# A change to a kernel

A Trainium2 kernel in raw Bass. Each change is traced through the code before it is run; then its result is given, and at the end why.

## The inputs

From the reference program:

~~~python
D_MODEL = 1024
BATCH = 1
SEQ = 256
DEPTH = 2
DEC_BATCH = 8
DEC_SEQ = 8
PAST_LEN = 1024
PAGE_SIZE = 128
D_MIX = D_MODEL
D_A = D_MIX // 2
H_A = 4
DV_A = D_A // H_A
DQK_A = DV_A // 2
D_B = D_MIX - D_A
H_B = 4
DK_B = D_B // H_B
DV_B = D_B // H_B
CONV_W = 4
CHUNK = 64
Q_BLOCK = 128
D_FF = 2816
N_EXPERTS = 8
TOP_K = 2
D_FF_E = 2816
ALPHA = (2 * DEPTH) ** 0.25
BETA_INIT = (8 * DEPTH) ** -0.25
LN_EPS = 1e-5
N_DENSE = (DEPTH + 1) // 2
N_MOE = DEPTH // 2
A_Q = 2 * H_A * DQK_A
A_K = 2 * H_A * DQK_A
A_V = H_A * DV_A
B_QKV = 3 * D_B
B_BETA = H_B
B_DECAY = H_B
B_GATE = D_B
D_IN = A_Q + A_K + A_V + B_QKV + B_BETA + B_DECAY + B_GATE
SPLIT_IDX = (A_Q, A_Q + A_K, A_Q + A_K + A_V, A_Q + A_K + A_V + B_QKV,
             A_Q + A_K + A_V + B_QKV + B_BETA, A_Q + A_K + A_V + B_QKV + B_BETA + B_DECAY)
kernel_name = 'hymba_diffattn_gdn_deepnorm_adaln_step'
~~~

The reference program's inputs, by name, type and shape:

~~~text
x_prompt: float32 [1, 256, 1024]
x_sample: float32 [8, 8, 1024]
cache_k: float32 [2, 80, 128, 4, 128]
cache_v: float32 [2, 80, 128, 4, 128]
state_conv: float32 [2, 8, 3, 1536]
state_delta: float32 [2, 8, 4, 128, 128]
page_table: int32 [8, 8]
c_prompt: float32 [1, 1024]
c_sample: float32 [8, 1024]
w_in: float32 [2, 1024, 3592]
w_out: float32 [2, 1024, 1024]
lam_params: float32 [2, 4, 64]
subln_a: float32 [2, 128]
conv_w: float32 [2, 4, 1536]
a_log: float32 [2, 4]
dt_bias: float32 [2, 4]
norm_b: float32 [2, 128]
ada_w: float32 [2, 1024, 6144]
ada_b: float32 [2, 6144]
ln1_g: float32 [2, 1024]
ln1_b: float32 [2, 1024]
ln2_g: float32 [2, 1024]
ln2_b: float32 [2, 1024]
dense_w_up: float32 [1, 1024, 5632]
dense_w_down: float32 [1, 2816, 1024]
moe_router: float32 [1, 1024, 8]
moe_router_b: float32 [1, 8]
moe_w_up: float32 [1, 8, 1024, 5632]
moe_w_down: float32 [1, 8, 2816, 1024]
~~~

## The kernel

This version passes the check below. Parts that the changes do not touch are left out, as marked.

~~~python
from contextlib import ExitStack
import math
import numpy as np
import concourse.bass as bass
from concourse import mybir
ALU = mybir.AluOpType
ACT = mybir.ActivationFunctionType
AX = mybir.AxisListType
F32 = mybir.dt.float32
I32 = mybir.dt.int32
P = 128
D = 1024
KT = D // P
SEQ = 256
NSEQ = 8
DSEQ = 8
NS = NSEQ * DSEQ
NTOK = SEQ + NS
DEPTH = 2
H = 4
DQK = 64
PAST = 1024
PAGE = 128
NPG = PAST // PAGE
NPOOL = 80
FF = 2816
FT = FF // P
NE = 8
CW = 4
D_IN = 3592
PB = 3 + SEQ + NSEQ * (3 + DSEQ) + 1
ALPHA = (2 * DEPTH) ** 0.25
LN_EPS = 1e-5
NEG = -1e30
LAM_INIT = [0.8 - 0.6 * math.exp(-0.3 * l) for l in range(DEPTH)]
SLOPE = [2.0 ** (-8.0 * (h + 1) / H) for h in range(H)]
LEVELS = [1, 2, 4, 8, 16, 32, 64]
TILES = [(0, 128), (128, 128), (256, 64)]
RING = 6
CH = 256
ADA_W = 2 * D
ADA_LATE = 2 * KT
WIN_COLS = [0, 256, 512, 768] + [1536 + 256 * j for j in range(6)] + [3080, 3336]
N_WIN = len(WIN_COLS)
N_VO = [6 + ADA_LATE + KT, 6 + ADA_LATE]
UP = FF // CH
DN_ROWS = [(0, 8), (8, 8), (16, 6)]
MLP_CH = 2 * UP + 4 * len(DN_ROWS)
MLP_POS = 36
POS_WIN = [KT, KT + N_WIN + N_VO[0] + MLP_POS]
POS_VO = [p + N_WIN for p in POS_WIN]
POS_MLP = [p + n for p, n in zip(POS_VO, N_VO)]
POS_ADA = [p + 2 for p in POS_VO]
POS_WO = [p + ADA_LATE for p in POS_ADA]
POS_NEXT = POS_WO[0] + 4
C_ID, C_TRI, C_TRIS, C_SAME, C_LEV = 0, 128, 256, 320, 384
C_SEQM = C_LEV + 7 * 128
C_LOW = C_SEQM + 8
C_ROW = C_LOW + 64
C_IOTA = C_ROW + 3
C_GRP = C_IOTA + NTOK
C_PAIR = C_GRP + 9
C_KQ = C_PAIR + 64
C_QV = C_KQ + 64
C_LIM = C_QV + 17
C_ADD = C_LIM + 9
NC = C_ADD + 9
# ... lines 68 to 76 stand in the diff
BGROUPS = [(512 * c, 512) for c in range(5)] + [(2560, 256)]
STAGES = [(0, 5, 6), (1, 4, 7), (2, 3)]
N_ST = len(STAGES)
ST_POS = [0, 108, 216]
XN = 512
BLOCKS = XN // P
LAYOUTS = [[((0, 224), (224, 32), (256, 32)), ((0, 320), (320, 32), (352, 32)),
            ((0, 224), (320, 128), (224, 96)), ((0, 320), (320, 96), (416, 96))],
           [((0, 200), (256, 64), (224, 32)), ((0, 320), (320, 64), (384, 32)), ((0, 224), (320, 128), (224, 96))],
           [((0, 96), (96, 96)), ((0, 128), (128, 128)), ((0, 224), (224, 160))]]
PARTS = [[(64, 2, 0, 0), (32, 4, 64, 64)], [(64, 2, 128, 0), (32, 4, 96, 64)]]
TALL = [[(0, 128, 0), (128, 96, 2)], [(0, 32, 0), (32, 128, 2)]]
SIDE = 36
def up_turn(x, j):
    return 6 * (j // 2) + j % 2 if x == 0 else 6 * (j // 4) + 2 + j % 4
def down_turn(x, d):
    return 72 + up_turn(x, d)
def columns(segments):
    return max(c0 + n for c0, n in segments)
def blocks_of(segments):
    return -(-columns(segments) // P)
def groups_of(n):
    return P // n if n in (32, 64) else 1
def row_pieces(c0, n):
    reach = {0: 128, 32: 32, 64: 64, 96: 32}
    out, at = [], 0
    while at < n:
        d = (c0 + at) % P
        m = min(reach[d], reach[at % P], n - at)
        out.append(((c0 + at) // P, d, at, m))
        at += m
    return out
def constant_tables():
    c = np.zeros((P, NC), np.float32)
    j, i = np.arange(P)[:, None], np.arange(P)[None, :]
    c[:, C_ID:C_ID + P] = j == i
    c[:, C_TRI:C_TRI + P] = j <= i
    js, is_ = j[:NS], i[:, :NS]
    c[:NS, C_TRIS:C_TRIS + NS] = (js <= is_) & (js // DSEQ == is_ // DSEQ)
    c[:NS, C_SAME:C_SAME + NS] = js // DSEQ == is_ // DSEQ
    for n, s in enumerate(LEVELS):
        c[:, C_LEV + n * P:C_LEV + (n + 1) * P] = (i // (2 * s) == j // (2 * s)) & (i % (2 * s) >= s) & (j % (2 * s) < s)
    c[:NS, C_SEQM:C_SEQM + 8] = np.arange(NS)[:, None] // DSEQ == np.arange(8)[None, :]
    e, f = np.arange(8)[:, None], np.arange(8)[None, :]
    c[:, C_LOW:C_LOW + 64] = (f < e).astype(np.float32).reshape(1, 64)
    row = np.arange(P)
    rh, ra, rm, rt = row // 32, (row // 16) % 2, (row // 8) % 2, row % 8
    c[:, C_ROW] = [SLOPE[h] for h in rh]
    c[:, C_ROW + 1] = rm == 0
    c[:, C_ROW + 2] = rm == 1
    c[:, C_GRP:C_GRP + 9] = (row % 32)[:, None] == np.arange(9)[None, :]
    for a in range(2):
        c[:, C_PAIR + 32 * a:C_PAIR + 32 * (a + 1)] = (ra == a)[:, None] & ((8 * rh + rt)[:, None] == np.arange(32)[None, :])
    c[:, C_KQ:C_KQ + 64] = (row % 32 < 16)[:, None] & ((32 * ((row // 8) % 2) + 8 * rh + rt)[:, None] == np.arange(64)[None, :])
    c[:, C_IOTA:C_IOTA + NTOK] = np.arange(1, NTOK + 1)[None, :]
    limits = [(0, 224, 1), (5, 32, 2), (5, 32, 0), (1, 200, 1), (4, 64, 2), (7, 32, 2), (2, 96, 1), (2, 128, 1), (2, 128, 0)]
    c[:, C_QV:C_QV + 17] = list(range(8)) + [r for r, _, _ in limits]
    c[:, C_LIM:C_LIM + 9] = [n for _, n, _ in limits]
    c[:, C_ADD:C_ADD + 9] = [w for _, _, w in limits]
    dp = np.full((P, 2, SEQ), NEG, np.float32)
    for qt in range(2):
        q, k = qt * P + np.arange(P)[:, None], np.arange(SEQ)[None, :]
        dp[:, qt] = np.where(q >= k, k - q, NEG)
# ... lines 140 to 160 left out
def trunk_kernel(nc, x_p, x_s, cache_k, cache_v, st_conv, st_delta, ptab, c_p, c_s, w_in, w_out, lam_p,
# ... lines 162 to 164 left out
    with ExitStack() as ctx:
# ... lines 166 to 169 left out
        ps = ctx.enter_context(nc.psum_tensor("ps", [P, 8, 512], F32))
# ... lines 171 to 201 left out
        onesm = sb("onesm", [P, P])
# ... lines 203 to 216 left out
        pt_sb = sb("pt_sb", [1, NSEQ * NPG], I32)
        rowb = mixT[:, :, :].rearrange("p k t -> p (k t)")[0:27, 0:3 * 512]
        ctmp = sb("ctmp", [P, 2, NTOK])
# ... lines 220 to 240 left out
        km0, km1, km2, km3, sG2, oG2, vn2, rr2, rT2 = [cut(512) for _ in range(9)]
        rv = cut(2 * NTOK).rearrange("p (a t) -> p a t", a=2)
# ... lines 243 to 253 left out
        LM1 = ctmp[:, :, :].rearrange("p a t -> p (a t)")[:, 0:512]
# ... lines 255 to 263 left out
        rTs, rrs, vns, oGs = (X0, X0, rT2), (LM0, LT1, rr2), (PP0, PP1, vn2), (XT0, XT1, oG2)
# ... lines 265 to 351 left out
        s_sTd = sem("s_probsT_last")
# ... lines 353 to 358 left out
        s_os = sem("attn_summed")
        s_or = sem("attn_rstd")
# ... lines 361 to 366 left out
        s_unit = sem("prompt_tile_product_taken")
# ... lines 368 to 373 left out
        s_gr = sem("g_r")
# ... lines 375 to 488 left out
        def _(sp):
# ... lines 490 to 516 left out
            for l in range(DEPTH):
# ... lines 518 to 538 left out
                def v_pages(s):
                    numbers = [sp.value_load(pt_sb[0:1, bass.ds(s * NPG + p, 1)], min_val=0, max_val=NPOOL - 1) for p in range(NPG)]
                    for p, pg in enumerate(numbers):
                        if l or not isinstance(s, int) or s:
                            sp.wait_ge(s_vd, 64 * l + s * NPG + p - 7)
# ... lines 544 to 548 left out
                for s in range(NSEQ):
                    sp.wait_ge(s_vd, 64 * l + (NSEQ - 2) * NPG + s + 1)
# ... lines 551 to 603 left out
        def _(pool):
            nc.gpsimd.memset(onesm[:], 1.0).then_inc(s_ones, 1)
# ... lines 606 to 617 left out
            for l in range(DEPTH):
# ... lines 619 to 622 left out
                def pages(s):
                    numbers = [pool.value_load(pt_sb[0:1, bass.ds(s * NPG + p, 1)], min_val=0, max_val=NPOOL - 1) for p in range(NPG)]
                    for p, pg in enumerate(numbers):
                        if not isinstance(s, int) or s > 0 or l > 0:
                            pool.wait_ge(s_kt, 64 * l + s * NPG + p - 7)
# ... lines 628 to 643 left out
                numbers = [pool.value_load(pt_sb[0:1, bass.ds((NSEQ - 1) * NPG + p, 1)], min_val=0, max_val=NPOOL - 1) for p in range(NPG)]
# ... lines 645 to 662 left out
        def _(pe):
# ... lines 664 to 685 left out
            def fill(n, b):
                for _ in range(n):
                    mm(ps[:, b, 0:P], onesm[:], mean1[:], start=True, stop=True)
# ... lines 689 to 927 left out
            def two_experts(segs, i):
# ... lines 929 to 1002 left out
                fill(10, 7)
# ... lines 1004 to 1014 left out
            fill(24, 7)
# ... lines 1016 to 1046 left out
            for l in range(DEPTH):
# ... lines 1048 to 1055 left out
                fill(10, 3)
# ... lines 1057 to 1076 left out
                def l2_sums(b):
# ... lines 1078 to 1082 left out
                    for o in range(2):
                        m = mm(ps[:, 6 + o, 0:NTOK], onesm[:], ctmp[:, o, :], start=True, stop=True)
# ... lines 1085 to 1154 left out
                def score_page(i, n):
                    g = NPAIR * l + i
                    a, p = n // NPG, n % NPG
                    if n == 0:
                        turn_key(i, 0)
                    if n + 1 < 2 * NPG:
# ... lines 1161 to 1177 left out
                def turn_probs(i):
# ... lines 1179 to 1184 left out
                    for p in range(NPG):
                        tr(ps[:, 5 + p // 4, (p % 4) * P:(p % 4 + 1) * P], scb[:, 0, p * P:(p + 1) * P], ident)
                    tr(ps[0:64, 4, P:2 * P], scb[:, 0, PAST:PAST + NS], ident).then_inc(s_sT, 1)
                def value_page(i, n):
                    g = NPAIR * l + i
                    a, p = n // NPG, n % NPG
                    if n == 0:
                        pe.wait_ge(s_sTc, g + 1)
                        pe.wait_ge(s_sTd, g + 1)
# ... lines 1194 to 1203 left out
                    if p == NPG - 1:
# ... lines 1205 to 1214 left out
                def tile_sets():
# ... lines 1216 to 1220 left out
                    def gate_rows(k, T):
# ... lines 1222 to 1224 left out
                        mm(ps[:, 4, 388:392], onesm[:], gcol, start=True, stop=True)
# ... lines 1226 to 1233 left out
                    def keys_by(k, T, f0):
                        begin(k)
                        c0 = P * T
                        for h in range(H):
                            m = mm(unit(h), pB[:, 4 + h, c0:c0 + P], pB[:, f0 + h, c0:c0 + P], start=True, stop=True)
                        m.then_inc(s_uw, 1)
                    def turned(k, src):
                        begin(k)
                        for h in range(H):
                            m = tr(unit(h), src[:, h, :], ident)
                        m.then_inc(s_uw, 1)
                    def product(k, a, b):
                        begin(k)
                        for h in range(H):
                            m = mm(unit(h), a[:, h, :], b[:, h, :], start=True, stop=True)
                        m.then_inc(s_uw, 1)
                    pe.wait_ge(*mods(l, 1))
                    pe.wait_ge(s_bt, l + 1)
                    pe.wait_ge(s_l2d, 4 * (l + 1))
                    for T in range(2):
                        gate_rows(2 * T, T)
                        yield
                        beta_rows(2 * T + 1, T)
                        yield
                    for T in range(2):
                        keys_by(4 + 3 * T, T, 4)
                        yield
                        keys_by(5 + 3 * T, T, 0)
                        yield
                        turned(6 + 3 * T, pB[:, 4:8, P * T:P * (T + 1)])
                        yield
                    X, XT, LM, PP = [[c3(PREP[T][i], P) for T in range(2)] for i in (9, 3, 8, 10)]
                    for T in range(2):
                        pe.wait_ge(s_lm, 17 * l + T + 1)
                        turned(10 + T, LM[T])
                        yield
                    for v in range(1, 7):
                        k = 6 + 6 * v
                        for T in range(2):
                            pe.wait_ge(s_lm, 17 * l + 2 * v + T + 1)
                            product(k + T, LM[T], X[T])
                            yield
                        for T in range(2 if v < 6 else 0):
                            product(k + 2 + T, XT[T], PP[T])
                            yield
                        for T in range(2):
                            product(k + (4 if v < 6 else 2) + T, PP[T], XT[T])
                            yield
                    rr, vn = [[c3(t[T], P) for T in range(2)] for t in (rrs, vns)]
                    QK, kd = [[c3(PREP[T][i], P) for T in range(2)] for i in (2, 5)]
                    LM2_, X2_, XT2_, PP2_ = [c3(PREP[2][i], NS)[0:NS] for i in (8, 9, 3, 10)]
                    def half(h, n=NS):
                        return ps[0:n, 7, h * NS:(h + 1) * NS]
                    def norm_sum(k, T):
                        begin(k)
                        pe.wait_ge(s_goq, 3 * l + T + 1)
                        mm(ps[:, 7, :], onesm[:], sGs[T], start=True, stop=True).then_inc(s_uw, 1)
                    def small_level(k, v):
                        begin(k)
                        pe.wait_ge(s_lm, 17 * l + 15 + v)
                        for h in range(H):
                            m = mm(half(h), LM2_[:, h, :], X2_[:, h, :], start=True, stop=True)
                        m.then_inc(s_uw, 1)
                    pe.wait_ge(s_gRc, 3 * l + 1)
                    turned(46, c3(rTs[0], P))
                    yield
                    begin(47)
                    gcol = small[0:NS, 32:36]
                    triT, same = C[0:NS, C_TRIS:C_TRIS + NS], C[0:NS, C_SAME:C_SAME + NS]
                    mm(ps[0:NS, 6, 384:388], triT, gcol, start=True, stop=True)
                    mm(ps[0:NS, 6, 388:392], same, gcol, start=True, stop=True)
                    for h in range(H):
                        mm(half(h, P), gcol[:, h:h + 1].to_broadcast([NS, P]), triT, start=True, stop=True)
                    for h in range(H):
                        m = mm(half(H + h, P), small[0:NS, 44 + h:45 + h].to_broadcast([NS, P]), ident[0:NS, 0:NS], start=True, stop=True)
                    m.then_inc(s_uw, 1)
                    yield
                    product(48, XT[0], rr[0])
                    yield
                    begin(49)
                    kS, qS = pB[:, 4:8, SEQ:NTOK], pB[:, 0:4, SEQ:NTOK]
                    for h in range(H):
                        mm(half(h), kS[:, h, :], kS[:, h, :], start=True, stop=True)
                    for h in range(H):
                        m = mm(half(H + h), kS[:, h, :], qS[:, h, :], start=True, stop=True)
                    m.then_inc(s_uw, 1)
                    yield
                    product(50, kd[0], vn[0])
                    yield
                    product(51, vn[0], QK[0])
                    yield
                    product(52, Sp, pB[:, 4:8, P:2 * P])
                    yield
                    begin(53)
                    pe.wait_ge(s_lm, 17 * l + 15)
                    for h in range(H):
                        m = tr(half(h), LM2_[:, h, :], ident[0:NS, 0:NS])
                    m.then_inc(s_uw, 1)
                    yield
                    pe.wait_ge(s_gRc, 3 * l + 2)
                    turned(54, c3(rTs[1], P))
                    yield
                    small_level(55, 1)
                    yield
                    product(56, XT[1], rr[1])
                    yield
                    norm_sum(57, 0)
                    yield
                    begin(58)
                    for h in range(H):
                        mm(half(h), XT2_[:, h, :], PP2_[:, h, :], start=True, stop=True)
                    for h in range(H):
                        m = mm(half(H + h), PP2_[:, h, :], XT2_[:, h, :], start=True, stop=True)
                    m.then_inc(s_uw, 1)
                    yield
                    begin(59)
                    for h in range(H):
                        mm(unit(h), vn[1][:, h, :], QK[1][:, h, :], start=True, stop=False)
                        m = mm(unit(h), Sp[:, h, :], c3(qd1, P)[:, h, :], start=False, stop=True)
                    m.then_inc(s_uw, 1)
                    yield
                    small_level(60, 2)
                    yield
                    product(61, kd[1], vn[1])
                    yield
                    begin(62)
                    for h in range(H):
                        m = mm(half(h), PP2_[:, h, :], XT2_[:, h, :], start=True, stop=True)
                    m.then_inc(s_uw, 1)
                    yield
                    begin(63)
                    for h in range(H):
                        m = tr(ps[0:NS, 7, h * P:(h + 1) * P], kS[:, h, :], ident)
                    m.then_inc(s_uw, 1)
                    yield
                    norm_sum(64, 1)
                    yield
                sets = tile_sets()
                def step():
                    next(sets, None)
                for n in range(2 * NPG):
                    score_page(0, n)
                    if n == 2 * NPG - 1:
                        score_new(0)
                    if n in LEAD_SETS:
                        step()
                for i in range(NPAIR - 1):
                    for j in range(2 * NPG + LEAD + 2):
                        if j >= LEAD + 2:
                            value_page(i, j - LEAD - 2)
                        if j < 2 * NPG:
                            score_page(i + 1, j)
                        if j == 2 * NPG - 1:
                            score_new(i + 1)
                        if j in PAIR_SETS:
                            step()
                        if j == 1 and i:
                            turn_out(i - 1)
                        if j == LEAD - 1:
                            turn_probs(i)
                def state_rows(b):
                    pe.wait_ge(s_kq, l + 1)
                    pe.wait_ge(s_S0[b], 64 * (l + 1))
                    for h in range(H):
                        for s in range(4 * b, 4 * b + 4):
                            g = 32 * (s % 4)
                            m = mm(ps[g:g + 32, 1 + b, h * P:(h + 1) * P],
                                   kqp[:, h, s:s + 2, :].rearrange("p s j -> p (s j)"), Ss[:, s, h, :], start=True, stop=True)
                    m.then_inc(s_kqS, 1)
                turn_out(NPAIR - 2)
                turn_probs(NPAIR - 1)
                for n in range(2 * NPG):
                    value_page(NPAIR - 1, n)
                    if n in LAST_SETS:
                        step()
                    if n == 13:
                        state_rows(0)
                state_rows(1)
                turn_out(NPAIR - 1)
                def attention_sum(g):
# ... lines 1414 to 1420 stand in the diff
                        pe.wait_ge(s_gSc, 32 * l + 8 * (h - 1))
                    for s in range(NSEQ):
                        m = mm(ps[:, 2 + 2 * (h % 2) + s // 4, (s % 4) * P:(s % 4 + 1) * P],
                               kdm[h % 2][s // 4][:, (s % 4) * P:(s % 4 + 1) * P],
# ... lines 1425 to 1431 stand in the diff
                    for b in range(2):
                        m = mm(ps[:, 0, h * P + 64 * b:h * P + 64 * b + 64], Rsb[:, 512 * b + h * P:512 * b + (h + 1) * P],
                               C[:, C_KQ:C_KQ + 64], start=True, stop=True)
# ... lines 1435 to 1463 stand in the diff
                    if c == 1:
                        state_update(2)
                        state_update(3)
                    if c >= 2:
                        pe.wait_ge(s_gSc, 32 * l + 8 * (c + 1))
                    w = take(POS_WO[l] + c)
                    two_tiles(w, WO_BANK[c], mixT).then_inc(s_chunk, 1)
                    if c:
                        ln_mean(4 * l + 1, (2 * c - 2, 2 * c - 1))
                def next_rows(ks):
                    if l == 0:
                        for k in ks:
                            ada_rows(1, 0, k, 6)
                ln(4 * l + 1, 6, lambda: next_rows((0,)))
                next_rows((1, 2, 3))
                if l:
                    fill(10, 3)
                ln(4 * l + 2, 0, lambda: next_rows((4,)))
                next_rows((5, 6, 7))
                if l:
                    fill(10, 3)
                if l == 0:
                    dense()
                else:
                    narrow(wr, 7, 2 * l + 1)
                    narrow_rows(DEPTH, 6).then_inc(s_rt, 1)
                    def token_rows(t):
                        c0, nt = TILES[t]
                        for k in range(KT):
                            m = tr(ps[0:nt, 2 * t + k // 4, (k % 4) * P:(k % 4 + 1) * P], hT[:, k, c0:c0 + nt], ident)
                        m.then_inc(s_hrT, 1)
                    token_rows(0)
                    pe.wait_ge(s_sel, 1)
                    for t, (c0, nt) in enumerate(TILES):
                        for u in range(t + 1):
                            nu = TILES[u][1]
                            mm(ps[0:nt, 7, 8 * t:8 * t + 8], onesm[0:nu, 0:nt] if u < t else tri[0:nt, 0:nt], route[0:nu, 0, u, 0:NE],
                               start=(u == 0), stop=(u == t))
                    for u, (c0, nu) in enumerate(TILES):
                        m = mm(ps[:, 7, 24:32], onesm[0:nu, :], route[0:nu, 0, u, 0:NE], start=(u == 0), stop=(u == 2))
                    m.then_inc(s_pos, 1)
                    token_rows(1)
                    token_rows(2)
                    fill(20, 6)
                    pe.wait_ge(s_hr, 4)
                    pe.wait_ge(s_route, 2)
                    for i in range(N_ST):
                        by_code(pe, i, lambda segs: (three_experts if i < 2 else two_experts)(segs, i))
                ln(4 * l + 3, 6 if l == 0 else 0)
                if l + 1 < DEPTH:
                    fill(10, 3)
            for k in range(KT):
                pe.wait_ge(s_lnin, KT * 8 + k + 1)
                for t, (c0, nt) in enumerate(TILES):
                    m = tr(ps[0:nt, 2 * t + k // 4, (k % 4) * P:(k % 4 + 1) * P], xT[:, k, c0:c0 + nt], ident)
                if k % 4 == 3:
                    m.then_inc(s_yT, 1)
        @block.scalar
        def _(act):
            A = nc.scalar.activation
            link = Chain(act, s_ca)
            def ln_exp_table():
                nc.scalar.preload_act_table_set("natural_log_exp_and_others")
# ... lines 1527 to 1548 left out
            def rinv(out, psum, scale, bias, last):
                act.wait_ge(*last)
                link(A(lnv[:, 0:psum.shape[-1]], psum, ACT.Ln, scale=scale, bias=cols[:, 1:2]))
                return A(out, lnv[:, 0:psum.shape[-1]], ACT.Exp, scale=-0.5, **({"bias": bias} if bias is not None else {}))
# ... lines 1553 to 1555 left out
            A(vecT[:, 0, 0:100], ps[:, 0, 0:100], ACT.Copy).then_inc(s_vec, 1)
            A(vecT[:, 1, 0:96], ps[:, 0, P:P + 96], ACT.Copy).then_inc(s_vec, 1)
            A(vecT[:, 2, 0:64], ps[:, 0, 2 * P:2 * P + 64], ACT.Copy).then_inc(s_vec, 1)
# ... lines 1559 to 1561 left out
            def mod_rows(l, q, bank):
# ... lines 1563 to 1565 left out
                A(mrow, ps[:, bank, :], ACT.Copy).then_inc(s_adE, 1)
            ln_stats(0)
            for l in range(DEPTH):
# ... lines 1569 to 1577 left out
                A(pBs[:, :, :, 0:3], ps[:, 7, 0:288].rearrange("p (f s r) -> p f s r", f=12, r=3), ACT.Copy).then_inc(s_histc, 1)
                def conv_silu(f):
                    act.wait_ge(s_conv, 12 * l + f + 1)
                    A(pB[:, f, 0:NTOK], ctmp[:, f % 2, :], ACT.Silu).then_inc(s_csil, 1)
                for c in range(N_WIN):
                    act.wait_ge(s_chunk, POS_WIN[l] + c + 1)
                    b = 2 * (c % 4)
                    if c < 4:
                        A(pA[:, 2 * c:2 * c + 2, :], ps[:, b:b + 2, 0:NTOK], ACT.Copy,
                          scale=DQK ** -0.5 if c < 2 else 1.0).then_inc(s_pev, 1)
                    elif c < 10:
                        f = 2 * (c - 4)
                        A(pB[:, f:f + 2, 3:3 + SEQ], ps[:, b:b + 2, 0:SEQ], ACT.Copy)
                        link(A(pBs[:, f:f + 2, :, 3:11], ps[:, b:b + 2, SEQ:NTOK].rearrange("p a (s r) -> p a s r", r=8), ACT.Copy))
                        A(tail[:, f:f + 2, 0:3], pB[:, f:f + 2, SEQ:SEQ + 3], ACT.Copy)
                        A(tail[:, f:f + 2, 3:27].rearrange("p f (s r) -> p f s r", r=3), pBs[:, f:f + 2, :, 8:11], ACT.Copy
# ... lines 1594 to 1602 left out
                for b in range(5):
                    if b < 4:
                        if b >= 1:
                            act.wait_ge(s_l2s, 4 * l + b)
                        A(ctmp[:], pB[:, 2 * b:2 * b + 2, 0:NTOK], ACT.Square).then_inc(s_l2q, 1)
# ... lines 1608 to 1619 left out
                for u in range(8):
# ... lines 1621 to 1637 left out
                    A(ptr[:, u % 2, 0:nk], ps[:, 4, 0:nk], ACT.Copy).then_inc(s_pTc, 1)
                    act.wait_ge(s_pV, 8 * l + u + 1)
                    A(oA[:, h, qt * P:(qt + 1) * P], ps[:, 5, 0:P], ACT.Copy).then_inc(s_pO, 1)
                act.wait_ge(s_ones, 10 + l + 1)
                def pair_q(i):
                    if l or not (isinstance(i, int) and i == 0):
                        act.wait_ge(s_sS, NPAIR * l + i)
                    for a in range(2):
                        for m_ in range(2):
                            r = slice(64 * m_, 64 * m_ + 64)
                            m = A(qbd[r, a, :, 16 * a + 8 * m_:16 * a + 8 * m_ + 8],
                                  pA[r, 0:H, bass.ds(SEQ + a * DSEQ + i * (2 * DSEQ), DSEQ)], ACT.Copy)
                    m.then_inc(s_qb, 1)
                def pair_k(i, ns):
                    g = NPAIR * l + i
                    for n in ns:
# ... lines 1654 to 1656 left out
                        A(ktb[:, n % 2, :], ps[:, n % 2, :], ACT.Copy).then_inc(s_ktA, 1)
# ... lines 1658 to 1660 left out
                def probs_out(i):
# ... lines 1662 to 1665 left out
                    A(ptb[:, 0:4, :], ps[:, 5, :].rearrange("p (a n) -> p a n", a=4), ACT.Copy).then_inc(s_sTc, 1)
                def rows_out(i, a):
# ... lines 1668 to 1670 left out
                    A(ob[:, a, :], ps[:, 4 + a, 256 - 256 * a:384 - 256 * a], ACT.Copy, scale=small[:, 111:112]).then_inc(s_ob, 1)
                def turned_out(i):
                    act.wait_ge(s_oT, NPAIR * l + i + 1)
                    A(oA[:, :, bass.ds(SEQ + i * (2 * DSEQ), 2 * DSEQ)].rearrange("p h (a t) -> p h a t", a=2),
                      ps[:, 6, 0:64].rearrange("p (a h t) -> p h a t", a=2, h=H), ACT.Copy).then_inc(s_sO, 1)
                def tile_sets():
# ... lines 1677 to 1680 left out
                    def copied(k, dst):
                        act.wait_ge(s_uw, N_SETS * l + k + 1)
                        A(dst, ps[:, 7, :], ACT.Copy).then_inc(s_unit, 1)
# ... lines 1684 to 1687 left out
                    def decayed_keys(k, T):
# ... lines 1689 to 1691 left out
                        for h in range(H):
                            m = A(c3(PREP[T][5], P)[:, h, :], ps[:, 7, h * P:(h + 1) * P], ACT.Copy, scale=small[:, b + 8 + h:b + 9 + h])
                        m.then_inc(s_unit, 1)
                    def small_copied(k):
                        act.wait_ge(s_uw, N_SETS * l + k + 1)
                        A(c3(PP2, NS)[0:NS], ps[0:NS, 7, 0:256].rearrange("p (h t) -> p h t", h=H), ACT.Copy).then_inc(s_unit, 1)
# ... lines 1698 to 1706 left out
                        decays(T)
                        yield
                    for T in range(2):
                        yield
                        yield
                        decayed_keys(6 + 3 * T, T)
                        yield
                    yield
                    yield
                    for v in range(1, 7):
                        for T in range(2):
                            copied(6 + 6 * v + T, PREP[T][10])
                            yield
                        for _ in range(4 if v < 6 else 2):
                            yield
                    copied(46, rrs[0])
                    yield
                    b = T_SUMS[2]
                    act.wait_ge(s_uw, N_SETS * l + 48)
                    act.wait_ge(s_gGc, 3 * l + 3)
                    A(Gb2, ps[:, 7, 0:256].rearrange("p (h t) -> p h t", h=H), ACT.Exp).then_inc(s_unit, 1)
                    A(QK2[0:NS], QK2[0:NS], ACT.Exp)
                    A(small[0:NS, b + 8:b + 12], small[0:NS, b + 8:b + 12], ACT.Exp).then_inc(s_gE, 1)
                    yield
                    copied(48, vns[0])
                    yield
                    yield
                    yield
                    copied(51, oGs[0])
                    act.wait_ge(s_unit, N_SETS * l + 52)
                    A(sGs[0], oGs[0], ACT.Square).then_inc(s_goq, 1)
                    yield
                    yield
                    yield
                    copied(54, rrs[1])
                    yield
                    small_copied(55)
                    yield
                    copied(56, vns[1])
                    yield
                    out_rstd(57, 0)
                    yield
                    yield
                    copied(59, oGs[1])
                    act.wait_ge(s_unit, N_SETS * l + 60)
                    A(sGs[1], oGs[1], ACT.Square).then_inc(s_goq, 1)
                    yield
                    small_copied(60)
                    yield
                    yield
                    yield
                    act.wait_ge(s_gE, 3 * l + 3)
                    act.wait_ge(s_uw, N_SETS * l + 64)
                    for h in range(H):
                        m = A(kd2[0:NS, h, :], ps[0:NS, 7, h * P:(h + 1) * P], ACT.Copy, scale=small[0:NS, b + 8 + h:b + 9 + h])
                    m.then_inc(s_unit, 1)
                    yield
                    out_rstd(64, 1)
                    yield
                sets = tile_sets()
                def step():
                    next(sets, None)
                pair_q(0)
# ... lines 1770 to 1776 stand in the diff
                    pair_k(i + 1, (0,))
                    for j in range(2 * NPG + LEAD + 2):
                        pair_k(i + 1, range(j + 1, min(j + 2, 2 * NPG)))
                        if j == 1 and i == 0:
                            pair_exp(0)
                        if j == LEAD + 1 + NPG:
                            rows_out(i, 0)
                        if j in PAIR_SETS:
                            step()
                        if j == 1 and i:
                            turned_out(i - 1)
                        if j == LEAD - 1:
                            probs_out(i)
                        if j == 2 * NPG + 1:
                            pair_exp(i + 1)
                    rows_out(i, 1)
                turned_out(NPAIR - 2)
                probs_out(NPAIR - 1)
                for n in range(2 * NPG):
                    if n == NPG - 1:
                        rows_out(NPAIR - 1, 0)
                    if n in LAST_SETS:
                        step()
                act.wait_ge(s_kqS, 2 * l + 1)
                A(Rsb[:, 0:512], ps[:, 1, :], ACT.Copy).then_inc(s_kqc, 1)
                rows_out(NPAIR - 1, 1)
                turned_out(NPAIR - 1)
                act.wait_ge(s_sO, NPAIR * (l + 1))
                act.wait_ge(s_unit, N_SETS * (l + 1))
                def square_out(h):
                    if h >= 2:
                        act.wait_ge(s_os, H * l + h - 1)
                    A(ctmp[:, h % 2, :], oA[:, h, :], ACT.Square).then_inc(s_oq, 1)
                def rinv_out(g):
# ... lines 1811 to 1822 stand in the diff
                square_out(0)
                square_out(1)
                rinv_out(0)
                square_out(2)
                rinv_out(1)
                right_rows()
                square_out(3)
                value_rows()
                rinv_out(2)
                act.wait_ge(s_goa, l + 1)
                A(sG2[:, 0:256].rearrange("p (h t) -> p h t", h=H), c3(oG2, NS), ACT.Square).then_inc(s_goq, 1)
                rinv_out(3)
                act.wait_ge(s_gos, l + 1)
                link(A(sG2[:, 0:256], ps[:, 7, 0:256], ACT.Ln, scale=1.0 / P, bias=cols[:, 1:2]))
                A(sG2[:, 0:256], sG2[:, 0:256], ACT.Exp, scale=-0.5).then_inc(s_gor, 1)
                ln_post(4 * l + 1, l, 0)
                ln_mod(4 * l + 2, l, 1)
                def silu(pos, e, n0, n, first):
                    for j in range(UP):
                        act.wait_ge(s_chunk, pos + 2 * j + 1 + e * MLP_POS)
                        if j >= 2 or not first:
                            act.wait_ge(s_ff, n0 + j - 1)
                        A(sil[:, j % 2, :, 0:n], ps[:, 4 * (j % 2):4 * (j % 2) + 2, 0:n], ACT.Silu).then_inc(s_sil, 1)
                def pack(segs, i):
                    N = columns(segs)
                    for k in range(KT):
                        act.wait_ge(s_xeT, KT * i + k + 1)
                        A(XEs[i][:, k, 0:N], ps[:, k, 0:N], ACT.Copy).then_inc(s_xe, 1)
                def silu_big(segs, c, i):
                    n = segs[0][1]
                    nt = BGROUPS[c][1] // P
                    act.wait_ge(s_bf, 6 * i + c)
                    act.wait_ge(*moe_done(i, up_turn(0, 4 * c + 1)))
                    if n <= 256:
                        m = A(silB[:, 0:nt, 0:n], ps[:, 0:nt // 2, :].rearrange("p b (u n) -> p (b u) n", u=2)[:, :, 0:n], ACT.Silu)
                    else:
                        for h in range(2):
                            m = A(silB[:, 0:nt, n // 2 * h:n // 2 * (h + 1)],
                                  ps[:, 2 * h:2 * h + nt // 2, :].rearrange("p b (u n) -> p (b u) n", u=2)[:, :, 0:n // 2], ACT.Silu)
                    m.then_inc(s_bs, 1)
                def silu_columns(dst, bank, G, c):
                    if G == 4 and c == 2:
                        A(dst[:, 0:P], ps[:, bank, 0:P], ACT.Silu)
                        return A(dst[0:64, P:2 * P], ps[0:64, bank, P:2 * P], ACT.Silu)
                    n = GROUPS[c][1] // G
                    return A(dst[:, 0:n], ps[:, bank, 0:n], ACT.Silu)
                def turned_columns(dst, bank, M, G, c):
                    if G == 4 and c == 2:
                        A(dst[:, 16:20, :], ps[:, bank, 0:P].rearrange("p (g t) -> p g t", g=4), ACT.Copy)
                        return A(dst[:, 20:22, :], ps[:, bank, P:P + 64].rearrange("p (g t) -> p g t", g=2), ACT.Copy)
                    J = GROUPS[c][1] // (G * P)
                    return A(dst[:, 8 * c:8 * c + G * J, :].rearrange("p (g j) t -> p j g t", g=G),
                             ps[:, bank, 0:J * P].rearrange("p (j g t) -> p j g t", j=J, g=G), ACT.Copy)
                def silu_small(segs, g, i):
                    M = segs[1 + g // 3][1]
                    G, c = groups_of(M), g % 3
                    act.wait_ge(s_sf, 6 * i + g)
                    act.wait_ge(*moe_done(i, up_turn(1, 8 * g + 3)))
                    if G == 1:
                        nt = GROUPS[c][1] // P
                        m = A(stores[g // 3][:, 8 * c:8 * c + nt, 0:M],
                              ps[:, 4:6, :].rearrange("p b (u n) -> p (b u) n", u=4)[:, 0:nt, 0:M], ACT.Silu)
                    else:
                        m = silu_columns(silS, 4, G, c)
# ... lines 1887 to 1895 left out
                def gate_rows(segs, banks, i):
                    per = 12 // blocks_of(segs)
                    for r in range(blocks_of(segs)):
                        act.wait_ge(s_gtT, 12 * i + per * (r + 1))
                        A(GT[:, r, :], ps[:, banks[r % 2], 0:NTOK], ACT.Copy).then_inc(s_gt, per)
                def three_experts(segs, i):
# ... lines 1902 to 1909 left out
                    if segs[0][1] <= 256:
                        gate_rows(segs, (4, 5), i)
                        act.wait_ge(*last)
                        A(yT[:, 0:4, 0:segs[0][1]], ps[:, 0:2, :].rearrange("p b (u n) -> p (b u) n", u=2)[:, :, 0:segs[0][1]], ACT.Copy).then_inc(s_fr, 1)
                        act.wait_ge(s_tr, i + 1)
                        A(frow[:, 0, :].rearrange("p (b n) -> p b n", b=2), ps[:, 0:2, :], ACT.Copy).then_inc(s_fr, 1)
                    else:
                        act.wait_ge(*last)
                        A(frow[:, 0, :].rearrange("p (b n) -> p b n", b=2), ps[:, 0:2, :], ACT.Copy).then_inc(s_fr, 2)
                        gate_rows(segs, (4, 5), i)
                def two_experts(segs, i):
                    pack(segs, i)
                    for x in range(2):
# ... lines 1923 to 1943 left out
                        if n == 96:
                            M, G, t0, _ = PARTS[x][0]
                            for g in range(G):
                                m = A(frow[t0 % P:t0 % P + M, t0 // P, 512 * g:512 * (g + 1)], ps[M * g:M * (g + 1), 4, :], ACT.Copy)
                        elif n == P:
                            m = A(frow[:, x, 0:512], ps[:, 4, :], ACT.Copy)
                        else:
                            r0, nr, b = TALL[x][0]
                            t0 = segs[x][0] + r0
                            m = A(frow[t0 % P:t0 % P + nr, t0 // P, :].rearrange("p (b n) -> p b n", b=2), ps[0:nr, b:b + 2, :], ACT.Copy)
# ... lines 1954 to 1965 left out
                else:
                    act.wait_ge(s_out, 16 * 8 * DEPTH)
                    for t, (c0, nt) in enumerate(TILES):
                        act.wait_ge(s_hrT, t + 1)
                        A(hrow[0:nt, t, :].rearrange("p (a n) -> p a n", a=2), ps[0:nt, 2 * t:2 * t + 2, :], ACT.Copy).then_inc(s_hr, 1)
# ... lines 1971 to 1978 left out
            A(yout[:, 0, 512:], ps[:, 1, :], ACT.Copy).then_inc(s_y, 1)
            A(yout[0:NS, 2, 512:], ps[0:NS, 5, :], ACT.Copy).then_inc(s_y, 1)
        @block.vector
        def _(dve):
# ... lines 1983 to 2016 left out
            def residual(src, k0, l, half, last=True):
# ... lines 2018 to 2023 left out
                t = seqs(ctmp[:, :, 0:NS])
# ... lines 2025 to 2027 left out
                m = V.tensor_tensor(xT[:, k0:k0 + 2, SEQ:], xT[:, k0:k0 + 2, SEQ:], ctmp[:, :, 0:NS], ALU.add)
# ... lines 2029 to 2045 left out
            for l in range(DEPTH):
                if l == 0:
                    for d in range(DEPTH):
                        for a in range(2):
                            link(V.tensor_tensor(ctmp[:, 0, 0:64], lamb[:, d, 128 * a:128 * a + 64], lamb[:, d, 128 * a + 64:128 * a + 128], ALU.mult))
                            m = V.tensor_reduce(lamw[:, d, a:a + 1], ctmp[:, 0, 0:64], AX.X, ALU.add)
# ... lines 2052 to 2068 left out
                for f in range(12):
# ... lines 2070 to 2073 left out
                    out_s = ctmp[:, f % 2, SEQ:].rearrange("p (s r) -> p s r", r=DSEQ)
                    out_p = ctmp[:, f % 2, 0:SEQ]
# ... lines 2076 to 2185 left out
                def pair_probs(i):
# ... lines 2187 to 2191 left out
                    V.tensor_copy(ptb[:, 4:8, :], ps[:, 6, :].rearrange("p (a n) -> p a n", a=4)).then_inc(s_sTd, 1)
# ... lines 2193 to 2346 left out
                for n in range(2 * NPG):
                    if n in LEAD_SETS:
# ... lines 2349 to 2352 left out
                for i in range(NPAIR - 1):
                    for j in PAIR_SETS:
# ... lines 2355 to 2357 left out
                        if j == LEAD - 1:
# ... lines 2359 to 2361 left out
                        if j == 2 * NPG - 1:
# ... lines 2363 to 2365 left out
                for _ in LAST_SETS:
                    step()
                def mix_out(h):
                    dve.wait_ge(s_or, H * l + h + 1)
                    V.scalar_tensor_tensor(out=mixT[:, h, :], in0=oA[:, h, :], scalar=lamw[:, l, 5:6], in1=rv[:, h % 2, :],
# ... lines 2371 to 2555 left out
                else:
# ... lines 2557 to 2567 left out
                    pw3 = ctmp[:, 0, 0:192].rearrange("p (t i j) -> p t i j", t=3, i=8)
                    pw4 = ctmp[:, 1, 0:192].rearrange("p (t i j) -> p t i j", t=3, i=8)
# ... lines 2570 to 2584 left out
                    pw = ctmp[:, 0, 0:64].rearrange("p (i j) -> p i j", i=8)
                    pw2 = ctmp[:, 1, 0:64].rearrange("p (i j) -> p i j", i=8)
                    pick = ctmp[:, 1, 64:64 + 17 * 8].rearrange("p (i j) -> p i j", j=8)
                    worth = ctmp[:, 0, 64:64 + 17 * 8].rearrange("p (i j) -> p i j", j=8)
# ... lines 2589 to 2650 left out
~~~

## The check

Each version is built for the chip and then run in the instruction-level simulator with its race detector on. The run must end, and the outputs must be finite and agree with the reference within bounds. A version can fail by a data race, a semaphore race, a deadlock, NaN or inf, wrong values, a read of memory that it has not written, or a refusal by the build. The simulator fills memory that was never written with NaN and refuses most reads of bytes that still belong to an earlier tile.

## Change 1, to the kernel above

~~~diff
--- before.py
+++ after.py
@@ -68,9 +68,10 @@
 NPAIR = NSEQ // 2
 LEAD = 4
 N_SETS = 65
-LEAD_SETS = [n for n in range(2 * NPG) if n not in (1, 3)]
-PAIR_SETS = [j for j in range(2 * NPG + LEAD + 2) if j % 2 or j >= 2 * NPG]
-LAST_SETS = [0, 1, 3, 4, 6, 7, 9, 10, 12]
+LEAD_SETS = [0, 2, 4, 6, 7, 8, 9, 10, 11, 12, 13, 14, 15]
+LEAD_COPIES = [1, 2, 5, 6, 7, 8, 9, 10, 11, 12, 13, 14, 15]
+PAIR_SETS = [1, 3, 5, 6, 7, 8, 9, 10, 11, 12, 13, 14, 15, 17, 19, 21]
+LAST_SETS = [1, 3, 5, 7]
 WO_BANK = [0, 6, 2, 4]
 T_SUMS = [64, 76, 112]
 GROUPS = [(0, 1024), (1024, 1024), (2048, 768)]
@@ -1414,7 +1415,7 @@
                     pe.wait_ge(s_oq, H * l + g + 1)
                     if g >= 2:
                         pe.wait_ge(s_or, H * l + g - 1)
-                    mm(ps[:, 3 + g % 2, 0:NTOK], onesm[:], ctmp[:, g % 2, :], start=True, stop=True).then_inc(s_os, 1)
+                    mm(ps[:, 6 - g % 2, 0:NTOK], onesm[:], ctmp[:, g % 2, :], start=True, stop=True).then_inc(s_os, 1)
                 def state_update(h):
                     pe.wait_ge(s_gkm, H * l + h + 1)
                     if h >= 2:
@@ -1425,7 +1426,7 @@
                                c3(vn2, P)[:, h, :], start=True, stop=True)
                     m.then_inc(s_gS, 1)
                 pe.wait_ge(s_sO, NPAIR * (l + 1))
-                fill(3, 6)
+                fill(4, 3)
                 attention_sum(0)
                 pe.wait_ge(s_kqc, 2 * (l + 1))
                 for h in range(H):
@@ -1435,29 +1436,29 @@
                 m.then_inc(s_gR, 1)
                 attention_sum(1)
                 attention_sum(2)
-                fill(3, 6)
+                fill(4, 3)
                 pe.wait_ge(s_unit, N_SETS * (l + 1))
                 pe.wait_ge(s_gRc, 3 * l + 3)
                 for h in range(H):
                     m = tr(ps[0:NS, 7, h * P:(h + 1) * P], c3(rT2, NS)[:, h, :], ident)
                 m.then_inc(s_gRt, 1)
-                fill(4, 6)
+                fill(4, 3)
                 pe.wait_ge(s_gr, l + 1)
                 for h in range(H):
                     m = mm(ps[0:NS, 7, h * P:(h + 1) * P], XT2[0:NS, h, :], c3(rr2, P)[0:NS, h, :], start=True, stop=True)
                 m.then_inc(s_gRt, 1)
                 attention_sum(3)
-                fill(3, 6)
+                fill(4, 3)
                 pe.wait_ge(s_gv, l + 1)
                 for h in range(H):
                     m = mm(ps[:, 0, h * P:h * P + NS], c3(vn2, P)[0:NS, h, :], QK2[0:NS, h, :], start=True, stop=True)
                 m.then_inc(s_gO, 1)
-                pe.wait_ge(s_or, H * (l + 1))
                 state_update(0)
                 pe.wait_ge(s_goq, 3 * l + 3)
                 mm(ps[:, 7, 0:256], onesm[:], sG2[:, 0:256], start=True, stop=True).then_inc(s_gos, 1)
+                pe.wait_ge(s_or, H * (l + 1))
                 state_update(1)
-                fill(3, 6)
+                fill(4, 1)
                 pe.wait_ge(s_mB, 3 * (l + 1))
                 pe.wait_ge(s_mA, H * (l + 1))
                 for c in range(4):
@@ -1770,7 +1771,7 @@
                 pair_k(0, (0,))
                 for n in range(2 * NPG):
                     pair_k(0, range(n + 1, min(n + 2, 2 * NPG)))
-                    if n in LEAD_SETS:
+                    if n in LEAD_COPIES:
                         step()
                 for i in range(NPAIR - 1):
                     pair_q(i + 1)
@@ -1811,12 +1812,12 @@
                     act.wait_ge(s_os, H * l + g + 1)
                     if g >= 2:
                         act.wait_ge(s_mA, H * l + g - 1)
-                    rinv(rv[:, g % 2, :], ps[:, 3 + g % 2, 0:NTOK], 1.0 / P, None, (s_or, H * l + g)).then_inc(s_or, 1)
+                    rinv(rv[:, g % 2, :], ps[:, 6 - g % 2, 0:NTOK], 1.0 / P, None, (s_or, H * l + g)).then_inc(s_or, 1)
                 def right_rows():
                     act.wait_ge(s_gRt, 2 * l + 1)
+                    A(rr2[0:NS, :], ps[0:NS, 7, :], ACT.Copy).then_inc(s_gr, 1)
                     A(c3(qd2, NS).rearrange("p h (b n) -> p h b n", b=2),
                       ps[:, 0, :].rearrange("p (h b q n) -> p h b q n", h=H, b=2, q=2)[:, :, :, 1, :], ACT.Copy)
-                    A(rr2[0:NS, :], ps[0:NS, 7, :], ACT.Copy).then_inc(s_gr, 1)
                 def value_rows():
                     act.wait_ge(s_gRt, 2 * l + 2)
                     A(vn2[0:NS, :], ps[0:NS, 7, :], ACT.Copy).then_inc(s_gv, 1)
~~~

### Trace

1. The hunks, in order.
 - Schedule lists: `LEAD_SETS`, `PAIR_SETS`, `LAST_SETS` are respelled and `LEAD_COPIES` is new. They place the 65 tile sets (bank 7, with small columns in banks 4 and 6) among the attention pages.
 - `attention_sum`: target bank goes from `3 + g % 2` to `6 - g % 2`, under `s_os`.
 - Five `fill` calls: from bank 6, three or four products, to bank 3 (four times) or bank 1 (the last), four products each.
 - The wait on `s_or` moves from before `state_update(0)` to before `state_update(1)`.
 - ACT lead loop: steps at `LEAD_COPIES`.
 - `rinv_out` reads `6 - g % 2`.
 - `right_rows`: the `rr2` copy with `s_gr` now comes before the `qd2` copy.

2. Do the set counts still close? Old: 14 lead, 14 for each of three pairs, 9 last: 14 + 42 + 9 = 65. New: 13 lead, 16 per pair, 4 last: 13 + 48 + 4 = 65. `LEAD_COPIES` has 2 + 11 = 13 entries. `N_SETS = 65` holds on each engine.

3. Does the lead loop deadlock, with PE at 0, 2, 4, 6, 7... and ACT at 1, 2, 5, 6, 7...? At n, ACT copies key page n+1 and then steps; that page is turned within PE's `score_page(0, n)`, before PE's step at n. Set 0: PE n=0, ACT n=1. Set 1: both at n=2. Set 2: PE 4, ACT 5. Set 3: both at 6. The last, set 12: both at 15. Each ACT step sits at or after PE's step for that set. PE's next set sits at a greater n than ACT's step (2 after 1, 4 after 2, 6 after 5, 7 after 6). The page handshake and the set handshake make no cycle.

4. Do the pair loops keep their landmarks? DVE walks `for j in PAIR_SETS` and acts at `j == LEAD - 1` (3) and `j == 2 * NPG - 1` (15); both values remain in the list. PE and ACT step at the same j. PE does value, score, step, then turns; ACT does key copy, rows, step, then `probs_out`. The relative order at one j is as before, so no new cycle appears.

5. Which sets land where? Lead holds 0 to 12, pair 0 holds 13 to 28, pair 1 holds 29 to 44, pair 2 holds 45 to 60, and the last loop 61 to 64. Formerly pair 2 began at set 42. Most sets write bank 7 alone, one at a time. Two kinds leave it: gate rows (sets 0 and 2) write bank 4 columns 384:392, at PE n=0 and n=4 of the lead, as before. Set 47 writes bank 6:
 `mm(ps[0:NS, 6, 384:388], triT, gcol, start=True, stop=True)` and `mm(ps[0:NS, 6, 388:392], same, ...)`.

6. Where does set 47 run? Old pair 2: sets 42, 43, 44, 45, 46, 47 at j = 1, 3, 5, 7, 9, 11. New pair 2: sets 45, 46, 47 at j = 1, 3, 5. So it moves from j=11 to j=5 of i=2.

7. Who else has bank 6 around j=5? At j=3, after its step, PE runs `turn_probs(2)`: for p = 4..7 it writes `ps[:, 6, (p % 4) * P:...]`, so p=7 fills columns 384:512. It signals `s_sT`. DVE's `pair_probs` then reads `V.tensor_copy(ptb[:, 4:8, :], ps[:, 6, :]...)` and increments `s_sTd`. Set 47's columns 384:392, partitions 0 to 63, lie inside that read.

8. Is set 47 ordered after the DVE read? The printed PE wait on `s_sTd` is in `value_page` at n == 0: `pe.wait_ge(s_sTd, g + 1)`. `value_page(2, 0)` comes at `j >= LEAD + 2`, thus j=6. At the old j=11 that wait had been passed; at j=5 it has not. PE's sequence is: j=3 step (set 46), `turn_probs(2)`; j=4 `score_page(3, 4)`; j=5 `score_page(3, 5)`, then set 47.

9. Can another chain carry the order? Set 47 opens with `begin(47)`, whose body is left out; the set protocol is release of bank 7 through `s_unit`. Set 46 is released by ACT's `copied(46, rrs[0])`, placed at ACT's j=3 step, before ACT's `probs_out(2)` and not dependent on DVE's read of bank 6. The wait `s_gRc >= 3 * l + 1` stands before set 46, itself before `turn_probs(2)`, so it cannot cover a later DVE read. The score pages at j=4 and 5 need ACT's key copies; page 5 is copied at ACT's j=4, after `probs_out(2)`, which copies bank 5 and signals `s_sTc`. That orders ACT's bank 5 read and not DVE's bank 6 read. Part of `probs_out` and `score_page` is left out, but no printed line joins `s_sTd` to PE before j=6.

10. What does the overlap mean? PE may write bank 6 while DVE still reads it, in the same quadrants 0 and 1. The Trainium skill's PSUM page says a TensorE write and a VectorE access to one bank and quadrant at once raise a collision, and that PSUM is to be semaphore-guarded by bank and quadrant. Even without a same-cycle hit, DVE could read gate sums in place of the transposed probabilities of page 7. It is an unordered write after read.

11. The remaining places. `attention_sum(0)` in bank 6 follows the `s_sO` wait, so `turned_out(3)` has read bank 6. Bank 5's value rows were read by `rows_out(3, 1)` before the final turning. `attention_sum(2)` and `(3)` wait on `s_or` of two sums earlier. `fill(4, 3)` uses bank 3, whose scores are long consumed. `state_update(0)` writes banks 2 and 3, which no sum uses now; `state_update(1)` writes 4 and 5, after the full `s_or` wait covers sum 3 in bank 5. `fill(4, 1)` follows the `s_kqc` wait, which covers the `Rsb` read of bank 1.

12. `right_rows`: the `qd2` read of bank 0 now follows `s_gr`. PE's next write to bank 0, the `s_gO` products, waits on `s_gv`, raised by `value_rows` later on ACT's queue, which the skill calls strict FIFO. DVE's use of `qd2` is in left-out lines. Nothing visible breaks there.

13. Ranking: the one fault found is set 47 at j=5 of pair 2, in layer 0 already, writing bank 6 columns 384:392 with no wait on DVE's `pair_probs(2)` read. The expected result is a report from the race detector on PSUM bank 6. The residual doubt is an ordering in the left-out bodies.

Verdict before the run: it fails with a data race (chance of passing: 13 in 100).

### Result

The version failed with a data race.

~~~text
PsumBankConflict: PSUM bank conflict (core 0): PE WRITE(ps) and the earlier DVE READ(ps) both use PSUM bank 6, partitions 0-31, and nothing orders them: the earlier instruction is DVE instruction #318 and engine PE is only synchronized with DVE instructions through #314.
Prior Instruction I-26431 : DVE TensorCopy out=[dt.float32@region_set+9856:[[12544, 128], [1, 512]]] in=[dt.float32@ps_set+3072:[[4096, 128], [1, 512]]]  update:S[s_probsT_last]++1
Current Instruction I-5549 :  PE Matmult wait:S[prompt_tile_product_taken]>=47 out=[dt.float32@ps_set+3456:[[4096, 64], [1, 4]]] in=[dt.float32@small_set+32:[[128, 64], [1, 4]], dt.float32@C_set+256:[[1847, 64], [1, 64]]] start_tensor_calc=True stop_tensor_calc=True tile_size=(64, 64) tile_position=(0, 0) 
~~~

## Trying a fix

Steps 6 to 8 found it. The PE Matmult waiting for `s_unit` at 47 is the 384:388 product of set 47; DVE #318 is the `ptb[:, 4:8, :]` copy in `pair_probs(2)`, and PE knows DVE only through #314. One repair is to make PE wait for that copy's `s_sTd` count, 3 in layer 0, before set 47 writes bank 6.

~~~diff
--- before.py
+++ after.py
@@ -1302,4 +1302,5 @@
                     gcol = small[0:NS, 32:36]
                     triT, same = C[0:NS, C_TRIS:C_TRIS + NS], C[0:NS, C_SAME:C_SAME + NS]
+                    pe.wait_ge(s_sTd, NPAIR * l + 3)
                     mm(ps[0:NS, 6, 384:388], triT, gcol, start=True, stop=True)
                     mm(ps[0:NS, 6, 388:392], same, gcol, start=True, stop=True)
~~~

The copy of pair 2 raises `s_sTd` to `NPAIR * l + 3`, so both bank 6 products now follow it. No cycle is visible: DVE makes that copy at j=3, from transposes that PE issued before set 47. The respelled lists and all set counts stay. The remaining risk is a second conflict in left-out bodies, such as scratch reuse by earlier sets or a reader of `qd2` that relied on `s_gr`. Chance of passing: 82 in 100.

The patched version passed the check.

The run confirms that one wait on `s_sTd` before set 47 removes the conflict in the simulator; the patched version was not run on a chip. It cures the fault by a real order and keeps every list of the change. What it gives up is the overlap of set 47's small products with DVE's read of bank 6. The wait is not the only possible repair: a list that placed set 47 at or after j = 6 of pair 2 would put it behind the wait in `value_page(2, 0)`, but that was not run. The body of DVE's branch at `j == LEAD - 1` is left out, so that the added wait closes no cycle rests on the run that passed. No hunk was tested alone.

## Why change 1 failed

The rule that decides the case is the Trainium skill's, on its PSUM page: accesses of two engines to one bank and quadrant must be ordered by a semaphore, whichever columns they touch. Before the change the wait in `value_page(2, 0)` at j = 6 stood ahead of set 47 at j = 11 and protected it.

On a chip the overlap could raise `PSUM_COLLISION`, and that page says colliding reads mostly return wrong data.

The trace in hindsight. The trace's forecast was right. Steps 5 to 9 decided it, and their counts and placements hold. Step 9 leaned on the left-out bodies of `begin` and of part of `score_page` and `probs_out`; the message settles that none of them orders PE behind the read. Step 11's "long consumed" for bank 3 rested on unprinted score readers, and step 12 left the readers of `qd2` open. The patched version adds only one wait and passes, so the simulator accepts both. The try's forecast named scratch reuse and `qd2` as risks, and neither showed.

To carry over. When a schedule list moves work earlier, find for each bank and quadrant it writes the wait that ordered it after the previous accesses there by other engines, and check at the new position that this wait, or another that gives the same order, has already been passed.
